# A change to a kernel

A Trainium2 kernel in Tile for eight cores. Each change is traced through the code before it is run; then its result is given, and at the end why.

## The inputs

From the reference program:

~~~python
D_MODEL = 1024
BATCH = 1
SEQ = 512
DEPTH = 2
CHUNK = 64
D_MIX = D_MODEL
D_CONV = D_MIX // 2
D_POOL = D_MIX - D_CONV
CONV_HEADS = 8
CONV_WIDTH = 31
POOL_WINDOWS = (2, 4, 8, 16)
N_POOL_GROUPS = len(POOL_WINDOWS)
POOL_GROUP = D_POOL // N_POOL_GROUPS
D_IN = 2 * D_CONV + D_POOL
PEER_HEADS = 8
N_KEYS = 128
N_EXPERTS = N_KEYS * N_KEYS
D_KEY = 256
D_HALF = D_KEY // 2
PEER_TOPK = 16
PEER_BLOCK = 128
EPS = 1e-6
kernel_name = "hybrid_conv_pool_peer_encoder"
_drawn_inputs = setup_float32
def setup_float32(seed: int = 0) -> dict:
    key = jax.random.key(0)
    ks = jax.random.split(key, 24)
    f32 = jnp.float32
    D = D_MODEL
    def nrm(k, shape, scale):
        return jax.random.normal(k, shape, f32) * scale
    return {
        "x": nrm(ks[0], (BATCH, SEQ, D), 1.0),
        "c": nrm(ks[1], (BATCH, D), 1.0),
        "w_ada": nrm(ks[2], (DEPTH, D, 6 * D), 0.5 * D ** -0.5),
        "b_ada": nrm(ks[3], (DEPTH, 6 * D), 0.02),
        "norm1_g": 1.0 + nrm(ks[4], (DEPTH, D), 0.05),
        "norm2_g": 1.0 + nrm(ks[5], (DEPTH, D), 0.05),
        "w_in": nrm(ks[6], (DEPTH, D, D_IN), D ** -0.5),
        "w_out": nrm(ks[7], (DEPTH, D_MIX, D), D_MIX ** -0.5),
        "conv_w": nrm(ks[8], (DEPTH, CONV_WIDTH, D_CONV), CONV_WIDTH ** -0.5),
        "conv_b": nrm(ks[9], (DEPTH, D_CONV), 0.02),
        "conv_ln_g": 1.0 + nrm(ks[10], (DEPTH, D_CONV), 0.05),
        "conv_ln_b": nrm(ks[11], (DEPTH, D_CONV), 0.02),
        "pool_w": nrm(ks[12], (DEPTH, N_POOL_GROUPS, POOL_GROUP, POOL_GROUP), POOL_GROUP ** -0.5),
        "pool_b": nrm(ks[13], (DEPTH, N_POOL_GROUPS, POOL_GROUP), 0.02),
        "pool_scale": 1.0 + nrm(ks[14], (DEPTH, D_POOL), 0.1),
        "peer_wq": nrm(ks[15], (DEPTH, D, PEER_HEADS * D_KEY), D ** -0.5),
        "peer_keys": nrm(ks[16], (DEPTH, PEER_HEADS, 2, N_KEYS, D_HALF), D_HALF ** -0.5),
        "peer_u": nrm(ks[17], (DEPTH, N_EXPERTS, D), D ** -0.5),
        "peer_v": nrm(ks[18], (DEPTH, N_EXPERTS, D), (PEER_HEADS * PEER_TOPK) ** -0.5),
        "final_g": 1.0 + nrm(ks[19], (D,), 0.05),
    }
def setup_float32(seed=0):
    import zlib
    import numpy as np
    out = dict(_drawn_inputs(seed))
    spreads = {}
    factors = {'norm1_g': 3.355,
     'norm2_g': 8.0,
     'conv_b': 8.0,
     'conv_ln_g': 5.498,
     'conv_ln_b': 8.0,
     'pool_b': 8.0,
     'peer_wq': 2.858,
     'peer_keys': 2.828,
     'peer_u': 3.158,
     'peer_v': 2.842}
    for name, (base, spread) in spreads.items():
        noise = np.random.default_rng([zlib.crc32(name.encode()), seed]).standard_normal(out[name].shape)
        drawn = base * np.exp(spread * noise) if base else spread * noise
        out[name] = __import__('jax').numpy.asarray(drawn.astype(out[name].dtype))
    for name, factor in factors.items():
        out[name] = (out[name] * factor).astype(out[name].dtype)
    return out
def setup_inputs():
    return {k: jnp.asarray(v).astype(jnp.bfloat16) for k, v in setup_float32(0).items()}
~~~

## The kernel

This version passes the check below. Parts that the changes do not touch are left out, as marked.

~~~python
from contextlib import contextmanager
import numpy as np
import concourse.bass as bass
from concourse import mybir
from concourse.kernels.custom_comms.mesh import tile_mesh_allgather_device, tile_mesh_alltoall_device
AF = mybir.ActivationFunctionType
ALU = mybir.AluOpType
AX = mybir.AxisListType
F32 = mybir.dt.float32
BF = mybir.dt.bfloat16
F16 = mybir.dt.float16
U32 = mybir.dt.uint32
I32 = mybir.dt.int32
GROUPS = [list(range(8))]
EPS = 1e-6
LAG = 2
CORES = ("core_a", "core_b", "hbm")
def input_shard_spec():
    return {
        "w_ada": (None, None, CORES),
        "b_ada": (None, CORES),
        "conv_w": (None, None, CORES),
        "conv_b": (None, CORES),
        "pool_w": (None, ("core_a", "core_b"), None, "hbm"),
        "pool_b": (None, ("core_a", "core_b"), "hbm"),
        "pool_scale": (None, CORES),
        "peer_u": (None, CORES, None),
        "peer_v": (None, CORES, None),
    }
def _core_table():
    t = np.zeros((8, 128, 24), np.float32)
    for r in range(8):
        g = r // 2
        w = 2 << g
        t[r, :, 0:4] = [1.0, float(g >= 1), float(g >= 2), float(g >= 3)]
        t[r, :, 4] = 1.0 / w
        t[r, :, 8:24] = 1.0 / np.minimum(np.arange(16) + 1.0, float(w))
    return t.reshape(8 * 128, 24)
def kernel(tc, ins, outs):
    nc = tc.nc
    P = nc.gpsimd
    out = outs[0]
    with tc.sbuf_pool(name="sb", bufs=1) as sb, tc.psum_pool(name="ps", bufs=1) as ps:
        def st(shape, dt, name, tag=None, bufs=None):
            kw = {}
            if tag is not None:
                kw["tag"] = tag
            if bufs is not None:
                kw["bufs"] = bufs
            return sb.tile(shape, dt, name=name, **kw)
        def pt(shape, dt, name, tag, bufs):
            return ps.tile(shape, dt, name=name, tag=tag, bufs=bufs)
        def gather(o, i, pat="R p f -> S p R f"):
            tile_mesh_allgather_device(tc, o, i, pat, replica_groups=GROUPS)
        def a2a(o, i):
            tile_mesh_alltoall_device(tc, o, i, replica_groups=GROUPS)
        def after(a, b):
            info = mybir.DependencyInfo(mybir.DependencyClass.NoSync, mybir.DependencyReason.DATA)
            tc.add_manual_dep(a.ins, b.ins.name, info, reason="order")
        class Ordered:
            def __init__(self):
                self.prev = None
            def _next(self, i):
                if self.prev is not None:
                    after(i, self.prev)
                self.prev = i
                return i
            def matmul(self, *a, **k):
                return self._next(nc.tensor.matmul(*a, **k))
            def transpose(self, *a, **k):
                return self._next(nc.tensor.transpose(*a, **k))
        T = Ordered()
        class Gated:
            def __init__(self, eng):
                self.eng = eng
                self.behind = []
            def __getattr__(self, name):
                f = getattr(self.eng, name)
                def call(*a, **k):
                    i = f(*a, **k)
                    for b in self.behind:
                        after(i, b)
                    return i
                return call
        V, S = Gated(nc.vector), Gated(nc.scalar)
        @contextmanager
        def gate(v, s=None):
            V.behind.append(v)
            if s is not None:
                S.behind.append(s)
            yield
            V.behind.pop()
            if s is not None:
                S.behind.pop()
        def hold(ap, n=1):
            w = nc.sync.dma_start(out=seen[0:1, 128 - n:128], in_=ap.bitcast(BF))
            after(w, loads_i[-1])
            loads_i.append(w)
        loads = []
        seen = st([1, 128], BF, "seen")
        def load(dst, src):
            i = nc.sync.dma_start(out=dst, in_=src)
            if loads_i:
                after(i, loads_i[-1])
            if len(loads) >= LAG:
                info = mybir.DependencyInfo(mybir.DependencyClass.Sync, mybir.DependencyReason.DATA)
                tc.add_manual_dep(i.ins, loads[-LAG].ins.name, info, reason="pace")
            loads_i.append(i)
            loads.append(i)
        loads_i = []
        table = nc.inline_tensor(_core_table())
        pid = nc.sync.partition_id()
        rowa = st([64, 128], BF, "rowa")
        rows = st([128, 128], BF, "rows")
        R_C, R_B, R_N1 = 0, 8, 32
        R_N2, R_FG, R_LG, R_LB, R_CB, R_PB, R_PS = 0, 16, 32, 48, 64, 66, 68
        V.memset(rowa[:], 0.0)
        V.memset(rows[:], 0.0)
        xin = st([64, 1024], BF, "xin", tag="oh", bufs=3)
        nc.sync.dma_start(out=rowa[R_C:R_C + 8, :], in_=ins["c"].rearrange("o (b p) -> (o b) p", p=128))
        nc.sync.dma_start(out=rowa[R_B:R_B + 12, :], in_=ins["b_ada"].rearrange("l (b p) -> (l b) p", p=128))
        nc.scalar.dma_start(out=rowa[R_N1:R_N1 + 16, :], in_=ins["norm1_g"].rearrange("l (b p) -> (l b) p", p=128))
        wada = {}
        def load_wada(l):
            wada[l] = []
            n = 2 if l == 0 else 4
            for h in range(n):
                k = 8 // n
                w = st([128, k, 768], BF, f"wada{l}{h}", tag="aw" if l == 0 else "u", bufs=3)
                load(w[:], ins["w_ada"][l, 128 * k * h:128 * k * (h + 1), :].rearrange("(k p) n -> p k n", p=128))
                wada[l] += [w[:, i] for i in range(k)]
        load_wada(0)
        for c in range(2):
            nc.sync.dma_start(out=xin[32 * c:32 * c + 32, :], in_=ins["x"][0, bass.ds(pid * 32 + 256 * c, 32), :])
        cws = {}
        for l in range(2):
            cws[l] = st([32, 128], BF, f"cw{l}")
            V.memset(cws[l][:], 0.0)
        for h in range(2):
            nc.scalar.dma_start(out=cws[0][0:31, 64 * h:64 * h + 64], in_=ins["conv_w"][0])
        coret = st([128, 24], F32, "coret")
        def load_small():
            nc.sync.dma_start(out=coret[:], in_=table[bass.ds(pid * 128, 128), :])
            for h in range(2):
                nc.sync.dma_start(out=rows[R_LG:R_LG + 16, 64 * h:64 * h + 64], in_=ins["conv_ln_g"].rearrange("l (b p) -> (l b) p", p=64))
                nc.sync.dma_start(out=rows[R_LB:R_LB + 16, 64 * h:64 * h + 64], in_=ins["conv_ln_b"].rearrange("l (b p) -> (l b) p", p=64))
            nc.sync.dma_start(out=rows[R_CB:R_CB + 2, 0:64], in_=ins["conv_b"][:, :])
            nc.sync.dma_start(out=rows[R_PB:R_PB + 2, 0:64], in_=ins["pool_b"].rearrange("l g p -> l (g p)"))
            nc.sync.dma_start(out=rows[R_PS:R_PS + 2, 0:64], in_=ins["pool_scale"][:, :])
            nc.sync.dma_start(out=rows[R_N2:R_N2 + 16, :], in_=ins["norm2_g"].rearrange("l (b p) -> (l b) p", p=128))
            nc.sync.dma_start(out=rows[R_FG:R_FG + 8, :], in_=ins["final_g"].rearrange("(b p) -> b p", p=128))
            for h in range(2):
                nc.sync.dma_start(out=cws[1][0:31, 64 * h:64 * h + 64], in_=ins["conv_w"][1])
        iotaf = st([128, 128], F32, "iotaf", tag="m", bufs=10)
        P.iota(iotaf[:], pattern=[[1, 128]], base=0, channel_multiplier=-1, allow_small_or_imprecise_dtypes=True)
        idb = st([128, 128], BF, "idb")
        V.tensor_scalar(out=idb[:], in0=iotaf[:], scalar1=0.0, scalar2=None, op0=ALU.is_equal)
        idh = st([128, 128], F16, "idh")
        V.tensor_scalar(out=idh[:], in0=iotaf[:], scalar1=0.0, scalar2=None, op0=ALU.is_equal)
        id2 = st([128, 64], BF, "id2")
        V.tensor_tensor(out=id2[:], in0=idb[:, 0:64], in1=idb[:, 64:128], op=ALU.add)
        ones = st([128, 128], F32, "ones")
        V.memset(ones[:], 1.0 / 1024)
        epsr = st([1, 128], F32, "epsr")
        V.memset(epsr[:], EPS)
        one1 = st([1, 64], F32, "one1")
        V.memset(one1[:], 1.0)
        ones5 = st([128, 128], F32, "ones5")
        V.memset(ones5[:], 0.0)
        for h in range(2):
            V.memset(ones5[64 * h:64 * h + 64, 64 * h:64 * h + 64], 1.0 / 512)
        iotae = st([128, 128, 16], F16, "iotae")
        iotak = st([128, 16, 16], F16, "iotak")
        P.iota(iotak[:], pattern=[[1, 16], [0, 16]], base=0, channel_multiplier=0, allow_small_or_imprecise_dtypes=True)
        vps = pt([128, 512], BF, "vps", "pG", 1)
        T.transpose(vps[:, 0:64], rowa[:], idb[0:64, 0:64])
        veca = st([128, 64], F32, "veca")
        V.tensor_copy(out=veca[:], in_=vps[:, 0:64])
        xps = pt([128, 1024], BF, "xps", "pT", 1)
        for b in range(8):
            T.transpose(xps[:, 64 * b:64 * b + 64], xin[:, 128 * b:128 * b + 128], idb[0:64, 0:64])
        xv = xps[:, 0:512].rearrange("p (b t) -> p b t", t=64)
        xs = {}
        for c in range(2):
            xs[0, c] = st([128, 8, 32], F32, f"xT{c}", tag="x", bufs=4)
            V.tensor_copy(out=xs[0, c][:], in_=xv[:, :, 32 * c:32 * c + 32])
        vec = st([128, 128], F32, "vec")
        def late_vecs():
            vp2 = pt([128, 512], BF, "vp2", "pG", 1)
            T.transpose(vp2[:, 0:128], rows[:], idb[:])
            V.tensor_copy(out=vec[:], in_=vp2[:, 0:128])
        cth = st([128, 8], F32, "cth")
        S.activation(cth[:], veca[:, R_C:R_C + 8], AF.Tanh, scale=0.5)
        cond = st([128, 8], F32, "cond")
        V.scalar_tensor_tensor(out=cond[:], in0=cth[:], scalar=1.0, in1=veca[:, R_C:R_C + 8], op0=ALU.add, op1=ALU.mult)
        condb = st([128, 8, 2], F16, "condb")
        V.tensor_copy(out=condb[:, :, 0], in_=cond[:])
        V.tensor_tensor(out=condb[:, :, 1], in0=cond[:], in1=condb[:, :, 0], op=ALU.subtract)
        mods = {}
        last = {}
        made = {}
        def make_mod(l):
            mp = pt([128, 512], F32, f"mp{l}", "pM", 1)
            for k in range(8):
                for cb in range(6):
                    last[f"mod{l}"] = T.matmul(mp[:, 2 * cb:2 * cb + 2], lhsT=wada[l][k][:, 128 * cb:128 * cb + 128], rhs=condb[:, k, :], start=(k == 0 and cb == 0), stop=(k == 7 and cb == 5))
                if k == 5:
                    yield
            mpc = st([128, 12], F32, f"mpc{l}")
            V.tensor_copy(out=mpc[:], in_=mp[:, 0:12])
            m6 = st([128, 6], F32, f"m6{l}")
            mv = mpc[:].rearrange("p (a b) -> p a b", b=2)
            V.tensor_tensor(out=m6[:], in0=mv[:, :, 0], in1=mv[:, :, 1], op=ALU.add)
            V.scalar_tensor_tensor(out=m6[:], in0=m6[:], scalar=0.5, in1=veca[:, R_B + 6 * l:R_B + 6 * l + 6], op0=ALU.mult, op1=ALU.add)
            mg = st([128, 8, 6], F32, f"mg{l}")
            made[l] = m6
            yield
            gather(mg[:], m6[:])
            mods[l] = m = st([128, 48], F32, f"mod{l}")
            src = mg[:].rearrange("p a b -> p (a b)")
            V.scalar_tensor_tensor(out=m[:, 8:16], in0=src[:, 8:16], scalar=1.0, in1=veca[:, R_N1 + 8 * l:R_N1 + 8 * l + 8], op0=ALU.add, op1=ALU.mult)
            V.tensor_copy(out=m[:, 0:8], in_=src[:, 0:8])
            yield src
        def finish_mod(l, src):
            m = mods[l]
            V.tensor_copy(out=m[:, 24:32], in_=src[:, 24:32])
            V.tensor_copy(out=m[:, 40:48], in_=src[:, 40:48])
            V.scalar_tensor_tensor(out=m[:, 32:40], in0=src[:, 32:40], scalar=1.0, in1=vec[:, R_N2 + 8 * l:R_N2 + 8 * l + 8], op0=ALU.add, op1=ALU.mult)
            V.tensor_scalar(out=m[:, 16:24], in0=src[:, 16:24], scalar1=0.5, scalar2=None, op0=ALU.mult)
        taps = {}
        def mix_taps(l):
            cps = pt([128, 1024], BF, f"cps{l}", "pT", 1)
            T.transpose(cps[:, 0:32], cws[l][:], idb[0:32, 0:32])
            cwt = st([128, 32], BF, f"cwt{l}", tag="cwt", bufs=2)
            V.tensor_scalar(out=cwt[:], in0=cps[:, 0:32], scalar1=0.5, scalar2=None, op0=ALU.mult)
            cwts[l] = cwt
        cwts = {}
        def mix_band(l):
            cwt = cwts[l]
            dg = st([128, 32, 64], BF, f"dg{l}", tag="dg", bufs=1)
            P.tensor_tensor(out=dg[:], in0=id2[:].unsqueeze(1).broadcast_to([128, 32, 64]), in1=cwt[:].unsqueeze(2).broadcast_to([128, 32, 64]), op=ALU.mult)
            taps[l] = dg
        def load_mix(l):
            w = {}
            w["wi"] = st([128, 8, 256], BF, f"wi{l}", tag="wi", bufs=1)
            src = ins["w_in"][l]
            load(w["wi"][:, :, 0:64], src[:, bass.ds(pid * 64, 64)].rearrange("(k p) n -> p k n", p=128))
            load(w["wi"][:, :, 64:128], src[:, bass.ds(pid * 64 + 512, 64)].rearrange("(k p) n -> p k n", p=128))
            load(w["wi"][:, :, 128:256], src[:, bass.ds((pid // 2) * 128 + 1024, 128)].rearrange("(k p) n -> p k n", p=128))
            w["pw"] = st([128, 64], BF, f"pw{l}", tag="pw", bufs=2)
            nc.sync.dma_start(out=w["pw"][:], in_=ins["pool_w"][l, 0])
            w["dg"] = taps[l]
            return w
        def load_wo(l, qs=(0, 1)):
            ts = []
            for q in qs:
                w = st([128, 4, 1024], BF, f"wo{l}{q}", tag="aw", bufs=3)
                for h in range(2):
                    load(w[64 * h:64 * h + 64], ins["w_out"][l, 512 * h + 256 * q:512 * h + 256 * q + 256, :].rearrange("(r p) n -> p r n", p=64))
                ts.append(w)
            return ts
        def load_wq(l, j):
            w = st([128, 8, 512], BF, f"wq{l}{j}", tag="wv", bufs=4)
            for h in range(2):
                load(w[:, 4 * h:4 * h + 4], ins["peer_wq"][l, 512 * h:512 * h + 512, 512 * j:512 * j + 512].rearrange("(k p) n -> p k n", p=128))
            return w
        def load_v(l, j):
            w = st([128, 16, 256], BF, f"v{l}{j}", tag="wv", bufs=4)
            for h in range(2):
                load(w[:, 8 * h:8 * h + 8], ins["peer_v"][l, 1024 * h:1024 * h + 1024, 256 * j:256 * j + 256].rearrange("(e p) d -> p e d", p=128))
            return w
        uts = {0: [], 1: []}
        us = {0: [], 1: []}
        def load_u(l, j):
            w = st([128, 2, 1024], BF, f"u{l}{j}", tag="u", bufs=3)
            us[l].append(w)
            load(w[:], ins["peer_u"][l, 256 * j:256 * j + 256, :].rearrange("(q p) d -> p q d", p=128))
        def flip_u(l, n):
            for k in range(n):
                e = len(uts[l])
                w = us[l][e // 2]
                tp = pt([128, 1024], BF, f"tp{l}{e}", "pT" if e % 2 == 0 else "pG", 1)
                for b in range(8):
                    T.transpose(tp[:, 128 * b:128 * b + 128], w[:, e % 2, 128 * b:128 * b + 128], idb[:])
                uT = st([128, 8, 128], BF, f"uT{l}{e}", tag="uT", bufs=16)
                eng = V.tensor_copy if l == 1 and e in (2, 5) else S.copy
                eng(out=uT[:].rearrange("p a b -> p (a b)"), in_=tp[:])
                uts[l].append(uT)
        nwarm = 0
        def warm(n):
            nonlocal nwarm
            nwarm += 1
            d = pt([128, 512], F32, f"warm{nwarm}", "pX", 2)
            for k in range(n):
                T.matmul(d[:], lhsT=idh[:], rhs=iotae[:, 0:32, :], start=True, stop=True)
        def load_keys(l):
            kn = st([128, 16, 128], BF, f"kn{l}", tag="s8", bufs=1)
            load(kn[:], ins["peer_keys"][l].rearrange("h p k d -> k (h p) d"))
            return kn
        def flip_keys(l, kn):
            kt = st([128, 16, 128], BF, f"kt{l}", tag="kt", bufs=1)
            for h in range(2):
                kp = pt([128, 1024], BF, f"kp{l}{h}", "pT" if h == 0 else "pG", 1)
                for j in range(8):
                    T.transpose(kp[:, 128 * j:128 * j + 128], kn[:, 8 * h + j, :], idb[:])
                S.copy(out=kt[:, 8 * h:8 * h + 8, :].rearrange("p a b -> p (a b)"), in_=kp[:])
            kts[l] = kt
        def rsqrt(v, name):
            n, w = v.shape[0], v.shape[1]
            def f(nm, dt=F32):
                return st([n, w], dt, f"{nm}{name}", tag=nm, bufs=1)
            ih, y, vh, t1 = f("rs_i", I32), f("rs_y"), f("rs_h"), f("rs_t")
            V.tensor_scalar(out=ih[:], in0=v.bitcast(I32), scalar1=1, scalar2=None, op0=ALU.logical_shift_right)
            V.tensor_scalar(out=y[:].bitcast(I32), in0=ih[:], scalar1=-1.0, scalar2=float(0x5F376908), op0=ALU.mult, op1=ALU.add)
            V.tensor_scalar(out=vh[:], in0=v, scalar1=-0.5, scalar2=None, op0=ALU.mult)
            for k in (1.50087896, 1.50000057):
                V.tensor_tensor(out=t1[:], in0=y[:], in1=y[:], op=ALU.mult)
                V.tensor_tensor(out=t1[:], in0=t1[:], in1=vh[:], op=ALU.mult)
                V.scalar_tensor_tensor(out=y[:], in0=t1[:], scalar=k, in1=y[:], op0=ALU.add, op1=ALU.mult)
            return y
        def bw(ap, w):
            return ap.unsqueeze(2).broadcast_to([ap.shape[0], ap.shape[1], w])
        def mean_sq(x, name, tag="pM"):
            rp = pt([128, 512], F32, f"rp{name}", tag, 1)
            T.matmul(rp[:, 0:32], lhsT=epsr[:], rhs=one1[:, 0:32], start=True, stop=False)
            sq = st([128, 8, 32], F32, f"sq{name}", tag="m", bufs=10)
            S.activation(sq[:], x, AF.Square)
            rd = st([128, 32], F32, f"rd{name}", tag="rd", bufs=2)
            last["rd"] = V.tensor_reduce(out=rd[:], in_=sq[:].rearrange("p b t -> p t b"), axis=AX.X, op=ALU.add)
            last[name + "r"] = T.matmul(rp[:, 0:32], lhsT=ones[:], rhs=rd[:], start=False, stop=True)
            return rp[:, 0:32]
        def norm_mod(x, a, b, name, rp, send):
            xa = st([128, 8, 32], F32, f"xa{name}", tag="m", bufs=10)
            after(V.tensor_tensor(out=xa[:], in0=x, in1=bw(a, 32), op=ALU.mult), last["rd"])
            r = rsqrt(rp, name)
            t = st([128, 8, 32], F32, f"t{name}", tag="m", bufs=10)
            V.tensor_tensor(out=t[:], in0=xa[:], in1=r[:].unsqueeze(1).broadcast_to([128, 8, 32]), op=ALU.mult)
            pair = st([128, 8, 2, 32], F16, f"pair{name}", tag="pair", bufs=2)
            if send is not None:
                hi = st([128, 8, 32], F16, f"hi{name}", tag="hi", bufs=2)
                V.tensor_tensor(out=hi[:], in0=t[:], in1=bw(b, 32), op=ALU.add)
                send(hi)
                S.copy(out=pair[:, :, 0, :], in_=hi[:])
                V.tensor_tensor(out=t[:], in0=t[:], in1=bw(b, 32), op=ALU.add)
                last["pair"] = V.tensor_tensor(out=pair[:, :, 1, :], in0=t[:], in1=hi[:], op=ALU.subtract)
            else:
                V.tensor_tensor(out=t[:], in0=t[:], in1=bw(b, 32), op=ALU.add)
                V.tensor_copy(out=pair[:, :, 0, :], in_=t[:])
                last["pair"] = V.tensor_tensor(out=pair[:, :, 1, :], in0=t[:], in1=pair[:, :, 0, :], op=ALU.subtract)
            return pair
        hgs, yrs, pairs, sps, gts, kts = {}, {}, {}, {}, {}, {}
        def head(l, c, rp=None):
            m = mods[l]
            if rp is None:
                rp = mean_sq(xs[l, c][:], f"a{l}{c}")
            pair = norm_mod(xs[l, c][:], m[:, 8:16], m[:, 0:8], f"a{l}{c}", rp, None)
            hgs[l, c] = hg = st([128, 8, 512], F16, f"hg{l}{c}", tag="r8", bufs=2)
            gather(hg[:], pair[:].rearrange("p a i t -> p (a i t)"))
        def heads(l, rps):
            m = mods[l]
            ps2 = [norm_mod(xs[l, 0][:], m[:, 8:16], m[:, 0:8], f"a{l}0", rps[0], None)]
            with gate(last["pair"]):
                ps2.append(norm_mod(xs[l, 1][:], m[:, 8:16], m[:, 0:8], f"a{l}1", rps[1], None))
            for c in range(2):
                hgs[l, c] = st([128, 8, 512], F16, f"hg{l}{c}", tag="r8", bufs=2)
            with tc.collective(replica_groups=GROUPS, shared_outs=[hgs[l, 0][:], hgs[l, 1][:]], sems=2) as cc:
                for c in range(2):
                    inc = cc.remote_dma_broadcast_einops(hgs[l, c][:], ps2[c][:].rearrange("p a i t -> p (a i t)"), remote_sem=cc.sems[c], repeat="R p f -> S p R f")
                    cc.wait_inc(cc.sems[c], inc, acquire=[hgs[l, c][:]])
        def zproj(l, c, w, tag):
            hg = hgs[l, c]
            zs = []
            for nm, c0 in (("zc", 0), ("zq", 128)):
                z = pt([128, 512], F32, f"{nm}{l}{c}", tag, 2)
                for i in range(2):
                    for b in range(8):
                        j = T.matmul(z[:, 0:256], lhsT=w["wi"][:, b, c0:c0 + 128], rhs=hg[:, :, 64 * b + 32 * i:64 * b + 32 * i + 32], start=(i == 0 and b == 0), stop=(i == 1 and b == 7))
                zs.append(z[:, 0:256])
            last["z"] = j
            return zs
        hist = {}
        def mix_a(l, c, w, zs, first=False):
# ... lines 383 to 386 left out
            if c == 0:
                V.memset(zp[:, 0:16], 0.0)
                V.memset(up[:, 0:30], 0.0)
            else:
                hz, hu = hist[l]
                V.tensor_copy(out=zp[:, 0:16], in_=hz[:, 256:272])
# ... lines 393 to 397 left out
            u = st([64, 256], F32, f"uu{l}{c}", tag="m", bufs=10)
            V.scalar_tensor_tensor(out=u[:], in0=th[:], scalar=1.0, in1=zc[0:64], op0=ALU.add, op1=ALU.mult)
            V.tensor_copy(out=up[0:64, 30:286], in_=u[:])
            gl = last["gl"] = V.tensor_tensor(out=up[64:128, 30:286], in0=u[:], in1=up[0:64, 30:286], op=ALU.subtract)
            def conv():
                hist["cv", l, c] = cv = pt([128, 512], F32, f"cv{l}{c}", *(("pS", 1) if first else ("pX", 2)))
                for k in range(0, 32, 2):
                    last["cv"] = T.matmul(cv[:, 0:257], lhsT=w["dg"][:, k:k + 2, :], rhs=up[:, k:k + 257], start=(k == 0), stop=(k == 30))
# ... lines 406 to 458 left out
            def half_mean(src, nm):
                rd = st([128, 16], F32, f"{nm}r{l}{c}", tag="rd2", bufs=2)
                last[nm + "r"] = V.tensor_reduce(out=rd[:], in_=src.rearrange("p r t -> p t r"), axis=AX.X, op=ALU.add)
                o = pt([128, 512], F32, f"{nm}{l}{c}", "pM", 1)
                if nm == "va":
                    T.matmul(o[:, 0:16], lhsT=epsr[:], rhs=one1[:, 0:16], start=True, stop=False)
                last["stat"] = T.matmul(o[:, 0:16], lhsT=ones5[:], rhs=rd[:], start=(nm != "va"), stop=True)
                return o[:, 0:16]
            def bt(ap):
                return ap.unsqueeze(1).broadcast_to([128, 8, 16])
# ... lines 469 to 501 left out
        def norm2(l, c):
            m = mods[l]
            rp = mean_sq(xm[l, c][:], f"b{l}{c}")
            h2[l, c] = hg = st([128, 8, 256], F16, f"h2g{l}{c}", tag="r4", bufs=3)
            pairs[l, c] = norm_mod(xm[l, c][:], m[:, 32:40], m[:, 24:32], f"b{l}{c}", rp, lambda hi: gather(hg[:], hi[:].rearrange("p a t -> p (a t)")))
        def query(l, c, wq):
            pair = pairs[l, c]
            qs = []
            for g in range(2):
                if g == 1:
                    yield
                qp = pt([128, 512], F32, f"qp{l}{c}{g}", "pA" if (l, c) == (1, 0) else "pX", 2)
                for j in range(8):
                    k = 8 * g + j
                    for b in range(8):
                        T.matmul(qp[:, 64 * j:64 * j + 64], lhsT=wq[k // 4][:, b, 128 * (k % 4):128 * (k % 4) + 128], rhs=pair[:, b], start=(b == 0), stop=(b == 7))
                qf = st([128, 8, 32], F32, f"qf{l}{c}{g}", tag="m", bufs=10)
                V.tensor_reduce(out=qf[:], in_=qp[:].rearrange("p (j i t) -> p j t i", i=2, t=32), axis=AX.X, op=ALU.add)
                qh = st([128, 8, 32], F16, f"qh{l}{c}{g}", tag="q", bufs=4)
                S.copy(out=qh[:], in_=qf[:])
                ql = st([128, 8, 32], F16, f"ql{l}{c}{g}", tag="q", bufs=4)
                last["ql"] = V.tensor_tensor(out=ql[:], in0=qf[:], in1=qh[:], op=ALU.subtract)
                qs.append((qh, ql))
            yield
            kt = kts[l]
            sp = pt([128, 4, 128], F32, f"sp{l}{c}", "pS", 1)
            for h in range(8):
                hq, hh = h % 4, h // 4
                for p in range(2):
                    hp = 2 * h + p
                    for i in range(2):
                        last["sp"] = T.matmul(sp[32 * hq:32 * hq + 32, 2 * hh + p, :], lhsT=qs[hp // 8][i][:, hp % 8, :], rhs=kt[:, hp, :], start=(i == 0), stop=(i == 1), tile_position=(0, 32 * hq))
            sps[l, c] = sp
            yield
        pqhs = {}
        def select(l, c):
            sp = sps[l, c]
            tv = st([128, 4, 16], F32, f"tv{l}{c}", tag="tv", bufs=2)
            ti = st([128, 4, 16], U32, f"ti{l}{c}", tag="ti", bufs=2)
            for r in range(4):
                if r == 2:
                    yield
                s2 = st([128, 128], F32, f"s2{l}{c}{r}", tag="s2", bufs=2)
                V.max(out=tv[:, r, 0:8], in_=sp[:, r, :])
                V.max_index(out=ti[:, r, 0:8], in_max=tv[:, r, 0:8], in_values=sp[:, r, :])
                V.match_replace(out=s2[:], in_to_replace=tv[:, r, 0:8], in_values=sp[:, r, :], imm_value=-3.0e38)
                V.max(out=tv[:, r, 8:16], in_=s2[:])
                V.max_index(out=ti[:, r, 8:16], in_max=tv[:, r, 8:16], in_values=s2[:])
            tif = st([128, 4, 16], F16, f"tif{l}{c}", tag="tif", bufs=2)
            V.tensor_copy(out=tif[:], in_=ti[:])
            yield
            comb = []
            for h2 in range(2):
                cb = st([128, 16, 16], F32, f"cb{l}{c}{h2}", tag="m", bufs=10)
                V.tensor_tensor(out=cb[:], in0=tv[:, 2 * h2, :].unsqueeze(2).broadcast_to([128, 16, 16]), in1=tv[:, 2 * h2 + 1, :].unsqueeze(1).broadcast_to([128, 16, 16]), op=ALU.add)
                comb.append(cb)
            bv = st([128, 2, 16], F32, f"bv{l}{c}", tag="bv", bufs=2)
            bj = st([128, 2, 16], U32, f"bj{l}{c}", tag="bj", bufs=2)
            for h2 in range(2):
                cf = comb[h2][:].rearrange("q a b -> q (a b)")
                c2 = st([128, 256], F32, f"c2{l}{c}{h2}", tag="c2", bufs=1)
                V.max(out=bv[:, h2, 0:8], in_=cf)
                V.max_index(out=bj[:, h2, 0:8], in_max=bv[:, h2, 0:8], in_values=cf)
                V.match_replace(out=c2[:], in_to_replace=bv[:, h2, 0:8], in_values=cf, imm_value=-3.0e38)
                V.max(out=bv[:, h2, 8:16], in_=c2[:])
                V.max_index(out=bj[:, h2, 8:16], in_max=bv[:, h2, 8:16], in_values=c2[:])
            sm = st([128, 2, 16], F32, f"sm{l}{c}", tag="sm", bufs=2)
            V.tensor_tensor(out=sm[:], in0=bv[:], in1=bv[:, :, 0:1].broadcast_to([128, 2, 16]), op=ALU.subtract)
            S.activation(sm[:], sm[:], AF.Exp)
            yield
            ab = st([128, 2, 2, 16], U32, f"ab{l}{c}", tag="ab", bufs=2)
            V.tensor_scalar(out=ab[:, 0], in0=bj[:], scalar1=4, scalar2=None, op0=ALU.logical_shift_right)
            V.tensor_scalar(out=ab[:, 1], in0=bj[:], scalar1=15, scalar2=None, op0=ALU.bitwise_and)
            abf = st([128, 2, 2, 16], F16, f"abf{l}{c}", tag="abf", bufs=2)
            V.tensor_copy(out=abf[:], in_=ab[:])
            pk = st([128, 3, 2, 16], F32, f"pk{l}{c}", tag="pk", bufs=2)
            for p in range(2):
                e1 = st([128, 2, 16, 16], F16, f"e1{l}{c}{p}", tag="e1", bufs=1)
                V.tensor_tensor(out=e1[:], in0=abf[:, p].unsqueeze(2).broadcast_to([128, 2, 16, 16]), in1=iotak[:].unsqueeze(1).broadcast_to([128, 2, 16, 16]), op=ALU.is_equal)
                V.tensor_tensor(out=e1[:], in0=e1[:], in1=tif[:].rearrange("q (h p) k -> q h p k", p=2)[:, :, p, :].unsqueeze(3).broadcast_to([128, 2, 16, 16]), op=ALU.mult)
                V.tensor_reduce(out=pk[:, p], in_=e1[:].rearrange("q h a k -> q h k a"), axis=AX.X, op=ALU.add)
            ss = st([128, 2], F32, f"ss{l}{c}", tag="ss", bufs=2)
            V.tensor_reduce(out=ss[:], in_=sm[:], axis=AX.X, op=ALU.add)
            V.reciprocal(out=ss[:], in_=ss[:])
            V.tensor_tensor(out=pk[:, 2], in0=sm[:], in1=ss[:].unsqueeze(2).broadcast_to([128, 2, 16]), op=ALU.mult)
            pq = st([128, 3, 32], F32, f"pq{l}{c}", tag="pq", bufs=2)
            V.transpose(pq[:].rearrange("q a b -> q (a b)"), pk[:].rearrange("q a b c -> q (a b c)"))
            pqh = st([128, 3, 32], F16, f"pqh{l}{c}", tag="pqh", bufs=2)
            V.tensor_copy(out=pqh[:], in_=pq[:])
            pqhs[l, c] = pqh
            yield
        def build(l, c, pqh, behind=None):
# ... lines 594 to 596 left out
            for h in range(2):
                def pb(j):
                    return pqh[:, j, 16 * h:16 * h + 16].unsqueeze(1).broadcast_to([128, 128, 16])
                oh1 = st([128, 128, 16], F16, f"oh1{l}{c}{h}", tag="oh", bufs=3)
                i = V.tensor_tensor(out=oh1[:], in0=iotae[:], in1=pb(0), op=ALU.is_equal)
                if behind is not None and h == 0:
                    after(i, behind)
                last[f"oh{h}"] = V.tensor_tensor(out=oh1[:], in0=oh1[:], in1=pb(2), op=ALU.mult)
                oh2 = st([128, 128, 16], F16, f"oh2{l}{c}{h}", tag="oh", bufs=3)
                V.tensor_tensor(out=oh2[:], in0=iotae[:], in1=pb(1), op=ALU.is_equal)
                for q in range(4):
                    if q % 2 == 0:
                        yield
                    gp = pt([128, 4, 128], F32, f"gp{l}{c}{h}{q}", "pG" if q % 2 == 0 else "pT", 1)
                    for t in range(4):
                        T.matmul(gp[:, t, :], lhsT=oh2[:, :, 4 * q + t], rhs=oh1[:, :, 4 * q + t], start=True, stop=True)
# ... lines 613 to 619 left out
        aps = {}
        def a_half(l, c, e):
            if (l, c) not in aw:
                aw[l, c] = st([128, 16, 256], F16, f"aw{l}{c}", tag="aw", bufs=3)
            if e % 2 == 0:
                aps[l, c] = pt([128, 512], F32, f"ap{l}{c}{e // 2}", "pA", 2)
            ap, i = aps[l, c], e % 2
            for b in range(8):
                T.matmul(ap[:, 256 * i:256 * i + 256], lhsT=uts[l][e][:, b, :], rhs=h2[l, c][:, :, 32 * b:32 * b + 32], start=(b == 0), stop=(b == 7))
            if i == 1:
                S.activation(aw[l, c][:, e - 1:e + 1].rearrange("p e f -> p (e f)"), ap[:], AF.Gelu)
        def a_tiles(l, c, ps_):
            for k in ps_:
                a_half(l, c, 2 * k)
                a_half(l, c, 2 * k + 1)
        def weigh(l, c, ks=range(4)):
            g = gts[l, c]
            for k in ks:
                v = aw[l, c][:, 4 * k:4 * k + 4].rearrange("p e (r t) -> p e r t", t=32)
                i = V.tensor_tensor(out=v, in0=v, in1=g[:, :, 4 * k:4 * k + 4, :].rearrange("p r e t -> p e r t"), op=ALU.mult)
            last["weigh"] = i
        ysd, yrv = {}, {}
        def values(l, c, vt, js, beside=()):
            if (l, c) not in ysd:
                ysd[l, c] = st([128, 2, 8, 128] if c == 1 else [128, 8, 2, 128], F16, f"ysd{l}{c}", tag="ysd", bufs=1)
            for j in js:
                yp = pt([128, 512], F32, f"yp{l}{c}{j}", "pA", 2)
                for i in range(2):
                    for e in range(16):
                        T.matmul(yp[:, 256 * i:256 * i + 256], lhsT=vt[j][:, e, 128 * i:128 * i + 128], rhs=aw[l, c][:, e], start=(e == 0), stop=(e == 15))
                    if beside:
                        w = beside.pop(0)
                        for f in w:
                            f() if callable(f) else next(f)
                yd = ysd[l, c][:, j // 2] if c == 1 else ysd[l, c][:, :, j // 2]
                S.copy(out=yd[:, :, 64 * (j % 2):64 * (j % 2) + 64].rearrange("p r (b t) -> p b r t", t=32), in_=yp[:].rearrange("p (b r t) -> p b r t", r=8, t=32))
                if (l, c) not in yrv:
                    yrv[l, c] = st([128, 2, 8, 128] if c == 1 else [128, 8, 2, 128], F16, f"yrv{l}{c}", tag="r4", bufs=3)
                if c == 1 and j % 2 == 1:
                    a2a(yrv[l, c][:, j // 2], ysd[l, c][:, j // 2])
                if c == 0 and j == 3:
                    swap0(l)
        def swap0(l):
            a2a(yrv[l, 0][:].rearrange("p r h f -> p r (h f)"), ysd[l, 0][:].rearrange("p r h f -> p r (h f)"))
        def settle(l, c, h=None):
            m = mods[l]
            if not h:
                xs[l + 1, c] = st([128, 8, 32], F32, f"x2{l}{c}", tag="x", bufs=4)
            yt = pt([128, 512], F32, f"yt{l}{c}{h}", "pM" if h else "pS", 1)
            b0, nb = (0, 8) if h is None else (4 * h, 4)
            for r in range(8):
                y = yrv[l, c][:, r] if h is None else yrv[l, c][:, h, r, :]
                T.matmul(yt[:, 0:32 * nb], lhsT=idh[:], rhs=y, start=(r == 0), stop=(r == 7))
            xc = xs[l + 1, c][:, b0:b0 + nb, :]
            V.tensor_tensor(out=xc, in0=yt[:, 0:32 * nb].rearrange("p (a b) -> p a b", b=32), in1=bw(m[:, 40 + b0:40 + b0 + nb], 32), op=ALU.mult)
            V.tensor_tensor(out=xc, in0=xc, in1=xm[l, c][:, b0:b0 + nb, :], op=ALU.add)
        def emit(c):
            x = xs[2, c][:]
            rp = mean_sq(x, f"f{c}")
            xa = st([128, 8, 32], F32, f"xf{c}", tag="m", bufs=10)
            V.tensor_tensor(out=xa[:], in0=x, in1=bw(vec[:, R_FG:R_FG + 8], 32), op=ALU.mult)
            r = rsqrt(rp, f"f{c}")
            ob = st([128, 8, 32], BF, f"ob{c}", tag="hi", bufs=2)
            V.tensor_tensor(out=ob[:], in0=xa[:], in1=r[:].unsqueeze(1).broadcast_to([128, 8, 32]), op=ALU.mult)
            yield
            op = pt([128, 1024], BF, f"op{c}", "pT", 1)
            for b in range(8):
                g, j = b // 2, b % 2
                T.transpose(op[32 * g:32 * g + 32, 128 * j:128 * j + 128], ob[:, b, :], idb[:], tile_position=(0, 32 * g))
            ot = st([128, 256], BF, f"ot{c}", tag="hi", bufs=2)
            V.tensor_copy(out=ot[:], in_=op[:, 0:256])
            og = st([128, 8, 256], BF, f"og{c}", tag="r4", bufs=3)
            gather(og[:], ot[:])
            for g in range(4):
                dst = out[0].rearrange("(c r t) n -> c t r n", c=2, t=32)[c, :, :, 256 * g:256 * g + 256]
                (nc.sync if g % 2 == 0 else nc.scalar).dma_start(out=dst, in_=og[32 * g:32 * g + 32])
            yield
        m0 = make_mod(0)
        next(m0)
        next(m0)
        mg0 = next(m0)
        rp = [mean_sq(xs[0, c][:], f"a0{c}") for c in range(2)]
        mix_taps(0)
        mix_band(0)
        mw = load_mix(0)
        load_small()
        P.iota(iotae[:], pattern=[[1, 128], [0, 16]], base=0, channel_multiplier=0, allow_small_or_imprecise_dtypes=True)
        load_u(0, 0)
        with tc.high_priority():
            heads(0, rp)
        hold(hgs[0, 1][0:1, 0, 0:1])
        load_u(0, 1)
        wo = load_wo(0, (0,))
        flip_u(0, 2)
        warm(3)
        with gate(last["pair"]):
            late_vecs()
            finish_mod(0, mg0)
            mix_taps(1)
        warm(2)
        zs = {}
        zs[0] = zproj(0, 0, mw, "pA")
        with tc.high_priority():
            a0 = mix_a(0, 0, mw, zs[0])
            next(a0)
            next(a0)
            next(a0)
        flip_u(0, 2)
        with tc.high_priority():
            next(a0)
        wo += load_wo(0, (1,))
        wq = [load_wq(0, j) for j in range(4)]
        kn = load_keys(0)
        load_u(0, 2)
        zs[1] = zproj(0, 1, mw, "pA")
        a1 = mix_a(0, 1, mw, zs[1], first=True)
        b0, b1 = (mix_b(0, c, wo) for c in range(2))
        with gate(last["ysv"]):
            next(a1)
        with tc.high_priority():
            next(b0)
            next(b0)
        next(a1)
        for j in range(3, 8):
            load_u(0, j)
        warm(4)
        with tc.high_priority():
            next(b0)
            norm2(0, 0)
        warm(9)
        q = query(0, 0, wq)
        with gate(last["pair"]):
            next(a1)
            next(q)
            next(q)
            next(a1)
        a_tiles(0, 0, range(1))
        flip_keys(0, kn)
        a_tiles(0, 0, range(1, 2))
        next(q)
        flip_u(0, 2)
        with gate(last["pair"]):
            next(b1)
        a_tiles(0, 0, range(2, 3))
        next(b1)
        flip_u(0, 2)
        s0 = select(0, 0)
        for k in range(4):
            next(s0)
        flip_u(0, 2)
        a_tiles(0, 0, range(3, 4))
        flip_u(0, 2)
        with tc.high_priority():
            next(b1)
        a_tiles(0, 0, range(4, 5))
        flip_u(0, 2)
        a_tiles(0, 0, range(5, 6))
        with tc.high_priority():
            norm2(0, 1)
        with gate(last["pair"]):
            g0 = build(0, 0, pqhs[0, 0])
            next(g0)
        flip_u(0, 2)
        mix_band(1)
        load_wada(1)
        a_tiles(0, 0, range(6, 7))
        m1 = make_mod(1)
        next(m1)
        a_tiles(0, 0, range(7, 8))
        q = query(0, 1, wq)
        next(q)
        next(q)
        next(g0)
        vt = [load_v(0, j) for j in range(4)]
        for j in range(3):
            load_u(1, j)
        next(q)
        next(g0)
        a_tiles(0, 1, range(0, 1))
        next(g0)
        a_tiles(0, 1, range(1, 2))
        next(g0)
        next(m1)
        with tc.high_priority():
            weigh(0, 0)
        mg1 = next(m1)
# ... lines 806 to 808 left out
        next(s1)
        with gate(last["weigh"]):
            next(s1)
        p1 = pqhs[0, 1]
        a_tiles(0, 1, range(2, 6))
        finish_mod(1, mg1)
        mw = load_mix(1)
        g1 = build(0, 1, p1, last["weigh"])
        next(g1)
        values(0, 0, vt, range(4), [[], [], [], [g1], [g1], [g1], [g1]])
        a_tiles(0, 1, range(6, 7))
        weigh(0, 1, range(3))
        a_tiles(0, 1, range(7, 8))
        weigh(0, 1, range(3, 4))
        wo = load_wo(1, (0,))
        wq = []
        def own(f, *a):
            def g():
                with tc.high_priority():
                    f(*a)
            return g
        def flips(n):
            return lambda: flip_u(1, n)
        def settle0():
            settle(0, 0)
        def head0():
            head(1, 0, rps[0])
            hold(hgs[1, 0][0:1, 0, 0:1])
            wo.extend(load_wo(1, (1,)))
            kt1.append(load_keys(1))
            load_u(1, 3)
            load_u(1, 4)
            wq.append(load_wq(1, 0))
        kt1 = []
        b0 = mix_b(1, 0, wo)
        rps = {}
        def z10():
            zs[0] = zproj(1, 0, mw, "pX")
            mx[0] = mix_a(1, 0, mw, zs[0])
            next(mx[0])
        def stat(c):
            rps[c] = mean_sq(xs[1, c][:], f"a1{c}", "pM" if c == 0 else "pS")
        mx = {}
        values(0, 1, vt, range(4), [
            [own(settle0), flips(1)],
            [own(stat, 0), own(head0), flips(1)],
            [flips(1)],
            [flips(1), lambda: wq.append(load_wq(1, 1)), lambda: load_u(1, 5), own(z10)],
            [own(lambda: (next(mx[0]), next(mx[0]))), flips(2), own(lambda: next(mx[0]))],
            [flips(1), lambda: wq.append(load_wq(1, 2)), lambda: load_u(1, 6), own(next, b0), flips(1), own(next, b0)],
            [],
            [lambda: wq.append(load_wq(1, 3)), lambda: load_u(1, 7), own(settle, 0, 1, 0)],
        ])
        with tc.high_priority():
            next(b0)
        flip_keys(1, kt1[0])
        with tc.high_priority():
            settle(0, 1, 1)
            stat(1)
            head(1, 1, rps[1])
            norm2(1, 0)
        flip_u(1, 2)
        warm(5)
        zs[1] = zproj(1, 1, mw, "pX")
        a1 = mix_a(1, 1, mw, zs[1])
        with tc.high_priority():
            next(a1)
            next(a1)
        q = query(1, 0, wq)
        with gate(last["ph"]):
            next(q)
            next(q)
        with tc.high_priority():
            next(a1)
            next(a1)
        a_half(1, 0, 0)
        next(q)
        a_half(1, 0, 1)
        s0 = select(1, 0)
        b1 = mix_b(1, 1, wo)
        with tc.high_priority():
            next(b1)
        with gate(last["mur"]):
            next(s0)
        flip_u(1, 1)
        a_half(1, 0, 2)
        with tc.high_priority():
            next(b1)
        with gate(last["yy"]):
            next(s0)
        a_half(1, 0, 3)
        flip_u(1, 2)
        a_tiles(1, 0, range(2, 3))
        with tc.high_priority():
            next(b1)
        a_tiles(1, 0, range(3, 4))
        x11 = last["x1"]
        with tc.high_priority():
            norm2(1, 1)
        flip_u(1, 2)
        a_tiles(1, 0, range(4, 5))
        flip_u(1, 1)
        with gate(x11):
            next(s0)
        q = query(1, 1, wq)
        next(q)
        next(q)
        a_tiles(1, 0, range(5, 6))
        next(q)
        a_tiles(1, 0, range(6, 8))
        with tc.high_priority():
            with gate(last["ql"]):
                next(s0)
                g0 = build(1, 0, pqhs[1, 0])
                next(g0)
        a_tiles(1, 1, range(0, 2))
        next(g0)
        a_tiles(1, 1, range(2, 3))
        next(g0)
        a_tiles(1, 1, range(3, 4))
        next(g0)
        next(g0)
        a_tiles(1, 1, range(4, 5))
        vt = [load_v(1, j) for j in range(4)]
        with tc.high_priority():
            weigh(1, 0)
        s1 = select(1, 1)
        with gate(last["oh1"]):
            for k in range(3):
                next(s1)
        with gate(last["weigh"]):
            next(s1)
        p1 = pqhs[1, 1]
        a_tiles(1, 1, range(5, 7))
        g1 = build(1, 1, p1)
        next(g1)
        values(1, 0, vt, range(4), [[], [], [], [], [g1], [g1, g1], [g1], []])
        weigh(1, 1, range(3))
        a_tiles(1, 1, range(7, 8))
        weigh(1, 1, range(3, 4))
        e0 = emit(0)
# ... lines 950 to 955 left out
~~~

## The check

Each version is built for the chip and then run in the instruction-level simulator with its race detector on. The run must end, and the outputs must be finite and agree with the reference within bounds. A version can fail by a data race, a semaphore race, a deadlock, NaN or inf, wrong values, a read of memory that it has not written, or a refusal by the build. The simulator fills memory that was never written with NaN and refuses most reads of bytes that still belong to an earlier tile. Tile gives a tile its slot at its first write; tiles of one tag take their slots in the order in which the code first writes them, while other ready work may be reordered; a deadlock over slots is found when the kernel is built. The race detector takes semaphore waits and drains, with what follows from them, as order. Queue order serves between TensorE's matmuls and transposes, except in the row-tile case below; on another engine it does not order a compute instruction's write after an earlier compute instruction's read, whatever the distance. It also counts as data races, when nothing orders them, two engines on one PSUM bank and 32-partition quadrant, reads included; two matmuls from different row tiles of one tiling mode into one bank and quadrant; and two Pool instructions in which different Q7 cores both read or both write the same 16 partitions, the cores being counted from each operand's start partition. A wait on an engine's compute instruction covers its earlier compute instructions. Most reads of SBUF or PSUM bytes last written under another tensor's name are refused, padding included.

## Change 1, to the kernel above

~~~diff
--- before.py
+++ after.py
@@ -129,9 +129,10 @@
                 w = st([128, k, 768], BF, f"wada{l}{h}", tag="aw" if l == 0 else "u", bufs=3)
                 load(w[:], ins["w_ada"][l, 128 * k * h:128 * k * (h + 1), :].rearrange("(k p) n -> p k n", p=128))
                 wada[l] += [w[:, i] for i in range(k)]
+                if l == 0 and h == 0:
+                    for c in range(2):
+                        nc.sync.dma_start(out=xin[32 * c:32 * c + 32, :], in_=ins["x"][0, bass.ds(pid * 32 + 256 * c, 32), :])
         load_wada(0)
-        for c in range(2):
-            nc.sync.dma_start(out=xin[32 * c:32 * c + 32, :], in_=ins["x"][0, bass.ds(pid * 32 + 256 * c, 32), :])
         cws = {}
         for l in range(2):
             cws[l] = st([32, 128], BF, f"cw{l}")
@@ -176,12 +177,14 @@
         T.transpose(vps[:, 0:64], rowa[:], idb[0:64, 0:64])
         veca = st([128, 64], F32, "veca")
         V.tensor_copy(out=veca[:], in_=vps[:, 0:64])
-        xps = pt([128, 1024], BF, "xps", "pT", 1)
-        for b in range(8):
-            T.transpose(xps[:, 64 * b:64 * b + 64], xin[:, 128 * b:128 * b + 128], idb[0:64, 0:64])
-        xv = xps[:, 0:512].rearrange("p (b t) -> p b t", t=64)
         xs = {}
-        for c in range(2):
+        xps = []
+        def flip_x():
+            xps.append(pt([128, 1024], BF, "xps", "pT", 1))
+            for b in range(8):
+                T.transpose(xps[0][:, 64 * b:64 * b + 64], xin[:, 128 * b:128 * b + 128], idb[0:64, 0:64])
+        def xcopy(c):
+            xv = xps[0][:, 0:512].rearrange("p (b t) -> p b t", t=64)
             xs[0, c] = st([128, 8, 32], F32, f"xT{c}", tag="x", bufs=4)
             V.tensor_copy(out=xs[0, c][:], in_=xv[:, :, 32 * c:32 * c + 32])
         vec = st([128, 128], F32, "vec")
@@ -204,14 +207,14 @@
             for k in range(8):
                 for cb in range(6):
                     last[f"mod{l}"] = T.matmul(mp[:, 2 * cb:2 * cb + 2], lhsT=wada[l][k][:, 128 * cb:128 * cb + 128], rhs=condb[:, k, :], start=(k == 0 and cb == 0), stop=(k == 7 and cb == 5))
-                if k == 5:
+                if k == (3 if l == 0 else 5):
                     yield
             mpc = st([128, 12], F32, f"mpc{l}")
             V.tensor_copy(out=mpc[:], in_=mp[:, 0:12])
             m6 = st([128, 6], F32, f"m6{l}")
             mv = mpc[:].rearrange("p (a b) -> p a b", b=2)
             V.tensor_tensor(out=m6[:], in0=mv[:, :, 0], in1=mv[:, :, 1], op=ALU.add)
-            V.scalar_tensor_tensor(out=m6[:], in0=m6[:], scalar=0.5, in1=veca[:, R_B + 6 * l:R_B + 6 * l + 6], op0=ALU.mult, op1=ALU.add)
+            last["m6"] = V.scalar_tensor_tensor(out=m6[:], in0=m6[:], scalar=0.5, in1=veca[:, R_B + 6 * l:R_B + 6 * l + 6], op0=ALU.mult, op1=ALU.add)
             mg = st([128, 8, 6], F32, f"mg{l}")
             made[l] = m6
             yield
@@ -696,27 +699,30 @@
             yield
         m0 = make_mod(0)
         next(m0)
-        next(m0)
+        flip_x()
+        xcopy(0)
+        rp = [mean_sq(xs[0, 0][:], "a00", "pS")]
+        with tc.high_priority():
+            next(m0)
         mg0 = next(m0)
-        rp = [mean_sq(xs[0, c][:], f"a0{c}") for c in range(2)]
-        mix_taps(0)
+        with gate(last["m6"]):
+            xcopy(1)
+            rp.append(mean_sq(xs[0, 1][:], "a01"))
+            mix_taps(0)
         mix_band(0)
         mw = load_mix(0)
         load_small()
         P.iota(iotae[:], pattern=[[1, 128], [0, 16]], base=0, channel_multiplier=0, allow_small_or_imprecise_dtypes=True)
-        load_u(0, 0)
         with tc.high_priority():
             heads(0, rp)
         hold(hgs[0, 1][0:1, 0, 0:1])
-        load_u(0, 1)
         wo = load_wo(0, (0,))
-        flip_u(0, 2)
-        warm(3)
+        load_u(0, 0)
+        warm(8)
         with gate(last["pair"]):
             late_vecs()
             finish_mod(0, mg0)
             mix_taps(1)
-        warm(2)
         zs = {}
         zs[0] = zproj(0, 0, mw, "pA")
         with tc.high_priority():
@@ -728,6 +734,7 @@
         with tc.high_priority():
             next(a0)
         wo += load_wo(0, (1,))
+        load_u(0, 1)
         wq = [load_wq(0, j) for j in range(4)]
         kn = load_keys(0)
         load_u(0, 2)
@@ -746,7 +753,8 @@
         with tc.high_priority():
             next(b0)
             norm2(0, 0)
-        warm(9)
+        flip_u(0, 2)
+        warm(5)
         q = query(0, 0, wq)
         with gate(last["pair"]):
             next(a1)
@@ -758,13 +766,18 @@
         a_tiles(0, 0, range(1, 2))
         next(q)
         flip_u(0, 2)
-        with gate(last["pair"]):
+        with tc.high_priority():
             next(b1)
-        a_tiles(0, 0, range(2, 3))
-        next(b1)
+        mur = last["mur"]
+        a_half(0, 0, 4)
+        with tc.high_priority():
+            next(b1)
+        a_half(0, 0, 5)
         flip_u(0, 2)
         s0 = select(0, 0)
-        for k in range(4):
+        with gate(mur):
+            next(s0)
+        for k in range(3):
             next(s0)
         flip_u(0, 2)
         a_tiles(0, 0, range(3, 4))
@@ -867,8 +880,8 @@
             stat(1)
             head(1, 1, rps[1])
             norm2(1, 0)
-        flip_u(1, 2)
-        warm(5)
+        flip_u(1, 4)
+        warm(2)
         zs[1] = zproj(1, 1, mw, "pX")
         a1 = mix_a(1, 1, mw, zs[1])
         with tc.high_priority():
@@ -890,14 +903,13 @@
             next(b1)
         with gate(last["mur"]):
             next(s0)
-        flip_u(1, 1)
         a_half(1, 0, 2)
         with tc.high_priority():
             next(b1)
         with gate(last["yy"]):
             next(s0)
         a_half(1, 0, 3)
-        flip_u(1, 2)
+        flip_u(1, 1)
         a_tiles(1, 0, range(2, 3))
         with tc.high_priority():
             next(b1)
~~~

### Trace

1. The hunks in order.
- H1: the two `xin` DMAs move between the loads of `wada00` and `wada01`.
- H2: the `xps` transposes (tag pT, bufs 1) become `flip_x`; the copies into tag x become `xcopy(c)`.
- H3: `make_mod(0)` yields at k == 3; `mp` is in pM, bufs 1.
- H4: `last["m6"]` is recorded.
- H5: new prologue order; the first `mean_sq` goes to pS; `load_u(0,0)` moves after `load_wo`; `flip_u(0,2)`, `load_u(0,1)` and `warm(2)` leave; `warm(8)`.
- H6: `load_u(0,1)` comes after `load_wo(0,(1,))`.
- H7: `flip_u(0,2)` and `warm(5)` after `norm2(0,0)`.
- H8: `b1` stages at high priority, `a_tiles(2,3)` split into halves 4 and 5, `gate(mur)`.
- H9, H10: layer-1 flips are redistributed.

2. H1. The `xin` DMAs are plain `nc.sync.dma_start`, outside the `load` chain. `pid` and `xin` are defined above. `xin` rows 0:32 and 32:64 are both written before `flip_x` reads them, and Tile draws the waits. Tag oh has three slots and no other user yet.

3. H2, H3, H5, TensorE order. `T` chains instructions in trace order: mod k=0..3 into `mp0` (pM), eight transposes into `xps` (pT), two matmuls into `rpa00` (pS), mod k=4..7, `rpa01` (pM), the `cps0` transpose (pT).
- Does an interleaved write clear the written-bits of `mp0`? The Trainium skill, page "PSUM — Partial Sum Buffer", says `first_mm` clears only the bank holding the output. `xps` and `rpa00` are live alongside `mp0`, so they sit in other banks, and k=4..7 still accumulate.
- k=0..3 read `wada00` (k=4 per tile); k=4..7 read `wada01`. The yield falls on the tile boundary.

4. PSUM slots in the prologue.
- pS: `rpa00` is released after `rsqrt` in `heads`. The next pS user is `cv` of `mix_a(0,1,first=True)`, which needs `hgs` and so follows `heads`.
- pM: `rpa01` waits for `mp0`, released by the `mpc` copy, whose matmuls are earlier on PE.
- pT: `cps0` waits for `xps`, last read by `xcopy(1)`. That copy is gated behind `m6`, which depends only on earlier matmuls. No cycle forms.
- Tags are unchanged (pG, pT, pM, pS, pX×2, pA×2), so eight banks as before.
- `xs[0,0]` and `xs[0,1]` are both set before `heads`. `last["rd"]` is from a01, earlier on VectorE than the `xa` that is ordered after it.

5. Layer-0 flips against loads. `flip_u` reads `us[l][e // 2]`.
- After `a0`'s third stage, `flip_u(0,2)` does e=0,1 from `us[0][0]`, loaded after `load_wo(0,(0,))`.
- After `norm2(0,0)`, e=2,3 come from u01, loaded in H6.
- `a_tiles(0,0,range(1))` and `range(1,2)` need e=0..3, which exist.
- The next flip gives e=4,5 before `a_half` 4 and 5. Later flips give 6..15 before their readers.
- Count: 2+2+2+2+2+2+2+2 = 16.

6. Tag u, bufs 3, and the load chain. The new chain is: wada00, wada01, wi×3, hold, wo00×2, u00, wo01×2, u01, wq00..03, kn, u02, u03, u04 and on.
- u00, u01 and u02 take three slots. u03 waits for u00, released by flips e=0,1.
- u04 waits for a free slot. u01 is now released by flips e=2,3, after `norm2(0,0)` on PE.
- Does anything before that flip on PE need a load behind u04? `zproj(0,1)` needs `wi`, `b0` needs `wo`, and `query` needs `wq`. All precede u04 in the chain.
- u05 waits for u02 (e=4,5). Before those flips stand `flip_keys` (`kn`, earlier in the chain) and the score matmuls.
- u06 waits for u03 (e=6,7), and u07 for u04 (e=8,9). Each is read only at e=12 and e=14.
- `wada1` (tag u) follows the last flips as before. Each wait of u03 to u07 points at a flip whose inputs are earlier in the chain.

7. Do collectives block behind the stalled sync queue? While u04 waits, `norm2(0,0)`'s gather and `mix_a(0,0)`'s exchange can run. The issuing engine is not printed. The flip e=2,3 on PE follows the `mean_sq` matmuls of `norm2(0,0)`, which follow the exchange that `b0` reads. If that exchange were issued on the sync engine, it is traced before `load_u(0,4)`, or Tile may order it ahead of a load without a slot. A slot cycle would be found at build; the printed lines show none.

8. Tag aw, bufs 3: wada00, wada01, wo00, then wo01 takes a slot released by the mod matmuls. Nothing about that changes. `hold` reads `hgs[0,1]` after the collective, and the wo loads follow it directly.

9. H7, pT and pG. `tp02` (pT) follows `tp00`, released by `S.copy`. `tp03` (pG) follows `tp01`. Each copy depends only on its own transposes and on a free uT slot (16 slots, four used). `warm(8)` reads `iotae` after `P.iota` and writes a pX tile that nothing reads; each matmul has `start=True, stop=True`.

10. H8. The first two stages of `mix_b` are left out. `last["mur"]` matches `last[nm + "r"]` in `half_mean`, and the layer-1 code reads it right after the first `next(b1)`, so the key exists.
- `ap` (pA) is allocated at `a_half` 4 and holds one slot across the second `next(b1)`. Half 4 writes columns 0:256 with its group closed at b=7. Half 5 opens with `start` at columns 256:512, which clears bits but not data. Gelu reads both halves afterwards.
- Could the stage in between want pA? At most it needs the second slot, whose previous tile was read by an earlier Gelu. `half_mean` uses pM, a different bank.
- `gate(mur)` orders VectorE instructions of `select` behind an earlier-traced reduce, a backward edge.
- The dropped `gate(last["pair"])` was a NoSync edge, so no data wait goes with it. `next(s0)` still runs four times.

11. H9, H10, layer-1 flips. `values` does 1+1+1+1+2+1+1 = 8. Then 4 (e=8..11), 1 (e=12), 2 (13,14), 1 (15), total 16.
- e=8..11 read u14 and u15, whose loads are traced at beside entries 1 and 3 and are unblocked by flips e=2,3 and e=4,5.
- Tag uT, bufs 16: uT1e takes the slot of uT0e, released by `a_half(0,1,e)`. All of those precede `values(0,1)` on PE.
- e=12 reads u16, which is loaded once u13 (e=6,7) is released. `a_half(1,0,e)` finds each `uts[1][e]` traced beforehand.
- pT and pG alternate after `flip_keys(1)`, each tile released by its copy.

12. Weighing. The arithmetic is unchanged and every read has a traced writer. The riskiest new access is the `rpa00` group and the `xps` transposes issued inside the open `mp0` accumulation. The tag `"pS"` in `mean_sq(xs[0, 0][:], "a00", "pS")` closes it, since pM would have waited on `mp0` for ever. The remaining exposure is a slot cycle through the omitted `mix_b` stages or the delayed release of u01. The version is expected to pass.

Verdict before the run: it passes the check (chance of passing: 80 in 100).

### Result

The version passed the check.

## Why change 1 passed

A near version deadlocked:

~~~text
concourse.bass_interp.DeadlockException: Deadlock detected!
Tile rpa00_194 (needed by I-195, InstMatmult from kernel.py::69) is waiting for a slot of tag 'pM' of pool 'ps' (bufs=1); all of that tag's slots are held by mp0_158.
If the tiles on a line above must be live at the same time, raise bufs= for their tag or give some of them another tag.
Core 0, ins I-200, InstMatmult from kernel.py::69 deadlocked waiting for instruction I-195, InstMatmult from kernel.py::69 to start in instruction I-200
Core 0, ins I-201, InstMatmult from kernel.py::69 deadlocked waiting for instruction I-200, InstMatmult from kernel.py::69 to start in instruction I-201
~~~

From that version to this one:

~~~diff
--- before.py
+++ after.py
@@ -702,5 +702,5 @@
         flip_x()
         xcopy(0)
-        rp = [mean_sq(xs[0, 0][:], "a00")]
+        rp = [mean_sq(xs[0, 0][:], "a00", "pS")]
         with tc.high_priority():
             next(m0)
@@ -708,5 +708,5 @@
         with gate(last["m6"]):
             xcopy(1)
-            rp.append(mean_sq(xs[0, 1][:], "a01", "pS"))
+            rp.append(mean_sq(xs[0, 1][:], "a01"))
             mix_taps(0)
         mix_band(0)
~~~

The exposed spot is the pause in `make_mod(0)`. With `if k == (3 if l == 0 else 5): yield`, 24 of the 48 matmuls into `mp0` (tag pM, bufs 1) remain, and `Ordered` chains the matmuls of `mean_sq` for a00 ahead of them on TensorE. `mp0` keeps its slot until `V.tensor_copy(out=mpc[:], in_=mp[:, 0:12])`, which needs all 48.

The rule comes from the code and the message: a tile first written inside that pause cannot share the one-slot tag of `mp0`. `mean_sq(xs[0, 0][:], "a00", "pS")` gives `rpa00` another bank. `rpa01` may use pM because it is traced after the last mod matmul.

The near version left a00 on the default `tag="pM"`. The message shows `rpa00_194`, needed by I-195, waiting for the slot held by `mp0_158`. I-200 and I-201 wait behind it; they are likely the second `mean_sq` matmul and the first k=4 matmul, which must run before `mp0` is released. That slot cycle yields no program. The original kernel also used pM for a00, safely, since both `mean_sq` calls followed all 48 matmuls.

The separate bank also keeps `start=True` of `rpa00` from clearing the bits of `mp0`: the Trainium skill, "PSUM — Partial Sum Buffer", confines that clearing to the output's bank.

On a chip. No chip run of this version is shown, and a pass in the simulator leaves that open.

The trace in hindsight. Steps 3, 4 and 12 decided it: step 12 named `"pS"` as the closing line and the pM wait on `mp0`, which the near run confirms.

Step 6 has two false points. "Each is read only at e=12 and e=14": u06 is read at e=12 and 13, u07 at e=14 and 15. It lists `query` as "before that flip on PE", but `query(0, 0, wq)` follows the e=2,3 flip. Both flip totals of 16 recount correctly.

Step 7 guessed at the exchange's engine and position. Step 4's next pS user, step 9's pT/pG succession and step 10's pA check rested on left-out `mix_a`/`mix_b` lines. The pass settles those slot-cycle doubts, the late u01 release included, for this build.

To carry over. When other matmuls are moved into the middle of an open accumulation on an ordered TensorE chain, check the tag of each PSUM tile they write, default arguments included. A one-slot tag shared with the open accumulator cannot be granted until matmuls queued behind it have run.
